# A change to a kernel

A Trainium2 kernel in raw Bass. Each change is traced through the code before it is run; then its result is given, and at the end why.

## The inputs

From the reference program:

~~~python
D_MODEL = 1024
BATCH = 1
SEQ = 256
DEPTH = 2
CTX_LEN = 256
GRID_W = 64
HEAD_DIM = 64
N_HEADS = 8
N_KV_HEADS = 2
GQA = N_HEADS // N_KV_HEADS
ATTN_WIDTH = N_HEADS * HEAD_DIM
KV_WIDTH = N_KV_HEADS * HEAD_DIM
WINDOW = 128
ATTN_BLOCK = 128
ATTN_SCALE = HEAD_DIM ** -0.5
ROPE_BASE = 10000.0
CONV_WIDTH = D_MODEL // 4
GM_WIDTH = D_MODEL // 4
GM_GROUPS = 4
GM_HEAD = GM_WIDTH // GM_GROUPS
CHUNK = 128
MIX_WIDTH = ATTN_WIDTH + CONV_WIDTH + GM_WIDTH
IN_WIDTH = ATTN_WIDTH + 2 * KV_WIDTH + 3 * CONV_WIDTH + 2 * GM_WIDTH
SPLIT_POINTS = (ATTN_WIDTH,
                ATTN_WIDTH + KV_WIDTH,
                ATTN_WIDTH + 2 * KV_WIDTH,
                ATTN_WIDTH + 2 * KV_WIDTH + CONV_WIDTH,
                ATTN_WIDTH + 2 * KV_WIDTH + 2 * CONV_WIDTH,
                ATTN_WIDTH + 2 * KV_WIDTH + 3 * CONV_WIDTH,
                ATTN_WIDTH + 2 * KV_WIDTH + 3 * CONV_WIDTH + GM_WIDTH)
N_GROUPS = 4
EXP_PER_GROUP = 8
TOP_K = 2
MOE_BLOCK = 128
def setup_inputs(seed=0):
    out = dict(first_inputs(seed))
    for name, value in second_inputs(seed + 1).items():
        if name != "x":
            out[name + "_2"] = value
    return out
def setup_inputs(seed=0):
    import zlib
    import numpy as np
    out = dict(_drawn_inputs(seed))
    spreads = {}
    factors = {'attn_sink': 8.0,
     'gm_bs': 5.396,
     'b_rg': 6.98,
     'b_re': 3.906,
     'swa_sinks_2': 8.0,
     'ssm_norm_w_2': 3.565,
     'norm_xq_w_2': 8.0,
     'norm_mem_w_2': 8.0}
    for name, (base, spread) in spreads.items():
        noise = np.random.default_rng([zlib.crc32(name.encode()), seed]).standard_normal(out[name].shape)
        drawn = base * np.exp(spread * noise) if base else spread * noise
        out[name] = __import__('jax').numpy.asarray(drawn.astype(out[name].dtype))
    for name, factor in factors.items():
        out[name] = (out[name] * factor).astype(out[name].dtype)
    return out
~~~

## The kernel

This version passes the check below. Parts that the changes do not touch are left out, as marked.

~~~python
from collections import defaultdict
from contextlib import ExitStack
import numpy as np
import concourse.bass as bass
from concourse import mybir
F32 = mybir.dt.float32
I32 = mybir.dt.int32
ALU = mybir.AluOpType
ACT = mybir.ActivationFunctionType
AX = mybir.AxisListType.X
P = 128
D = 1024
DC = D // P
DEPTH = 2
# ... lines 15 to 17 left out
E = 32
NG, EPG = 4, 8
# ... lines 20 to 23 left out
RING = 4
TILE = DC * 512
UNROLL = 4
OVERFLOW = tuple((2 * n - 1) // (P + 1) for n in (4 * P, 2 * P))
SLOT_BLOCKS = (8, 4)
XS_W = SLOT_BLOCKS[0] * P + P
NO_ROW = 4096
ADA_TILES = 12
IN2_TILES, OUT2_TILES, MEM_TILES = 12, 4, 5
STREAM = ("x0", "qb", "kb", "vb", "x1", "x2", "ga", "gb", "z0", "z1")
# ... lines 34 to 83 left out
def program(nc, d, ctx):
    def sb(name, shape, dt=F32):
        return ctx.enter_context(nc.sbuf_tensor(name, shape, dt))
    def sem(name):
        return ctx.enter_context(nc.semaphore(name))
    cst = sb("cst", [P, CONST_W])
    ring = sb("ring", [P, RING, DC, 512])
    S = sb("S", [P, 4, D])
# ... lines 92 to 94 left out
    lnB = sb("lnB", [P, 2, D])
# ... lines 96 to 100 left out
    wide = sb("wide", [P, E], I32)
# ... lines 102 to 106 left out
    ps = ctx.enter_context(nc.psum_tensor("ps", [P, 8, 512], F32))
    def const(name, w=P, off=0):
        return cst[:, _C[name] + off:_C[name] + off + w]
    ident = const("ident")
    iota = const("iota")
    class Carve:
        def __init__(self, start=0):
            self.at = start
        def __call__(self, *shape):
            n = int(np.prod(shape))
            v = scr[:, self.at:self.at + n]
            self.at += n
            assert self.at <= SCR, self.at
            if len(shape) == 2:
                v = v.rearrange("p (a b) -> p a b", a=shape[0])
            if len(shape) == 3:
                v = v.rearrange("p (a b c) -> p a b c", a=shape[0], b=shape[1])
            return v
    hT8 = hT[:, :].rearrange("p (c t) -> p c t", c=DC)
    hT16 = hT[:, :].rearrange("p (c t) -> p c t", c=16)
    xs_lo = hT[:, 0:3 * XS_W].rearrange("p (c t) -> p c t", c=3)
    cv = Carve()
# ... lines 129 to 132 left out
    cv = Carve(attn_end)
# ... lines 134 to 142 left out
    lnS = Carve(cv.at - 2056)(2, D)
    cv = Carve()
    xgT = cv(2, DC, 128)
    eb = cv(2, 512)
    gbuf = cv(2, 512)
    gT = cv(2, 4, 128)
    ysb = cv(2, D)
    xs_hi = cv(5, XS_W)
    wr = cv(DC, 36)
    rb = cv(36)
    mst = cv(ADA_TILES, P)
    cv = Carve()
    lg = cv(4, 36)
# ... lines 156 to 162 stand in the diff
    R = cv(2, 512).rearrange("p k (t e) -> p k t e", t=4)
    ov3 = cv(8, 32)
    ov4 = cv(8, 32)
    assert cv.at <= 3072, cv.at
    cv = Carve(3072)
    oh = cv(2, 4 * 32).rearrange("p k (t e) -> p k t e", t=4)
    t32 = cv(2, 4 * 32).rearrange("p k (t e) -> p k t e", t=4)
    rk = cv(160)
# ... lines 171 to 180 stand in the diff
    bo40 = cv(2, 4 * 40).rearrange("p k (t e) -> p k t e", t=4)
    u40 = cv(2, 4 * 40).rearrange("p k (t e) -> p k t e", t=4)
    un = cv(2, 4 * 32).rearrange("p k (t e) -> p k t e", t=4)
    tabf = cv(40)
    assert cv.at <= 7168, cv.at
    cv = Carve(8192)
    yg = [cv(2, D), cv(2, D)]
    cv = Carve(attn_end)
# ... lines 189 to 199 left out
    cv = Carve(attn_end)
# ... lines 201 to 212 left out
    memV = hb[:, 0:2, :].rearrange("p a (c t) -> p (a c) t", c=4)
# ... lines 214 to 235 left out
    mx = col(2)
# ... lines 237 to 243 left out
    rt = [col(4) for _ in range(12)]
    g4 = [col(16).rearrange("p (t g) -> p t g", t=4) for _ in range(3)]
# ... lines 246 to 266 left out
    memT_d = nc.dram_tensor("memT_scratch", (DEPTH, P, 2048), F32, kind="Internal").ap()
# ... lines 268 to 271 left out
    ring_full = [sem(f"ring_full{i}") for i in range(RING)]
    acc_full, acc_free = sem("acc_full"), sem("acc_free")
    av_full, av_free = sem("av_full"), sem("av_free")
    mem_rows, mem_norm, mem_out, mem_in = sem("mem_rows"), sem("mem_norm"), sem("mem_out"), sem("mem_in")
    kv_out = sem("kv_out")
# ... lines 277 to 288 left out
    ln1_in, ln2_in = sem("ln1_in"), sem("ln2_in")
    cols_ready, modc_ready = sem("cols_ready"), sem("modc_ready")
    mixed_out = sem("mixed_out")
    plan_ready, dest_ready = sem("plan_ready"), sem("dest_ready")
# ... lines 293 to 311 left out
    rows_T = sem("rows_T")
    xs_act, xs_dve = sem("xs_act"), sem("xs_dve")
    m_xc = sem("m_xc")
    m_h1, m_h3 = sem("m_h1"), sem("m_h3")
    m_e = sem("m_e")
    m_g = sem("m_g")
    m_gt, m_ge = sem("m_gt"), sem("m_ge")
    m_y, m_ye = sem("m_y"), sem("m_ye")
    m_yw = [sem("m_yw0"), sem("m_yw1")]
    tab_in, tab_out = sem("tab_in"), sem("tab_out")
    ov = [{n: sem(f"ov{l}_{n}") for n in ("w1_in", "w3_in", "w2_in", "rows_T", "h13",
# ... lines 323 to 329 left out
    def scb(n):
        return ps[:, 6 + n % 2, :]
# ... lines 332 to 345 left out
    blocks_before = [0, E]
    slot_blocks_before = [0, SLOT_BLOCKS[0]]
    released = {}
    for l in range(DEPTH):
# ... lines 350 to 355 stand in the diff
        return 16 * (6 * DEPTH + 7 * (l + 1))
    def rows_of(l):
        return 2 if l < DEPTH - 1 else 1
    def loads(l, n):
        return 16 * n * sum(rows_of(k) for k in range(l + 1))
    def memory_tile(g):
        flat = ring[:, g % RING, :, :].rearrange("p c n -> p (c n)")
# ... lines 363 to 366 left out
    def _(pe):
        T = defaultdict(int)
        mm = nc.tensor.matmul
# ... lines 370 to 389 left out
        def tile(g):
            pe.wait_ge(ring_full[g % RING], 16 * (g // RING + 1))
# ... lines 392 to 434 left out
        def gqa_score(qT, kT, lo, hi):
            def score(n, h):
                bank = sc_bank()
                o = HD * (h % 2)
                mm(bank[:, 0:hi(n) - lo(n)], qT[o:o + HD, h // 2, n * P:(n + 1) * P],
                   kT[o:o + HD, h // GQA, lo(n):hi(n)], start=True, stop=True).then_inc(sc_full, 1)
            return score
        for l in range(DEPTH):
# ... lines 443 to 490 left out
            if l == 0:
# ... lines 492 to 500 left out
                for t in range(nt):
                    queries(t)
                    if t == 0:
                        pe.wait_ge(mem_norm, 1)
                        nc.tensor.transpose(tp_bank()[:, 0:80], nmem_rows,
                                            ident[0:80, 0:80]).then_inc(tp_full, 1)
# ... lines 507 to 626 left out
            pe.wait_ge(mem_in, 16 * (2 * l + 1))
# ... lines 628 to 633 left out
            mm(bank[:, 0:E], const("ustrict"), chosen[:, 0:E], start=True, stop=True)
            for u in range(nt):
                mm(bank[:, (u + 1) * E:(nt + 1) * E], const("ones"), chosen[:, 0:(nt - u) * E], start=(u == 0),
                   stop=False)
            last = mm(bank[:, E:nt * E], const("ustrict"), chosen[:, E:nt * E], start=False, stop=True)
# ... lines 639 to 642 left out
            nb = SLOT_BLOCKS[0]
            for k in range(2):
                for t in range(nt):
                    last = mm(bank[:, 0:nb], R[:, k, t, :], bo[:, k, t, 0:nb],
                              start=(k == 0 and t == 0), stop=(k == 1 and t == nt - 1))
            last.then_inc(acc_full, 1)
            memory_keys(8 * DC - T["keys"])
            B0, G0 = blocks_before[l], baseM[l]
            pe.wait_ge(acc_free, T["acc"])
            pe.wait_ge(av_free, T["av"])
# ... lines 653 to 680 stand in the diff
                    for q in range(2 if not is_wide or cols > 512 else 1):
                        if not is_wide:
                            out = ps[64 * q:64 * q + 64, bank,
                                     0 if cols > 512 else half * q:half if cols > 512 else half * (q + 1)]
                            last = mm(out, lhs(c)[:, 0:64], w(c)[:, half * q:half * (q + 1)],
                                      start=(c == 0), stop=(c == n - 1))
                        elif cols > 512:
                            last = mm(ps[:, bank + q, :], lhs(c), w(c)[:, half * q:half * (q + 1)],
                                      start=(c == 0), stop=(c == n - 1))
                        else:
# ... lines 691 to 735 stand in the diff
            pe.wait_ge(dest_ready, l + 1)
            n_over = pe.value_load(ovid[0:1, 8:9], min_val=0, max_val=8)
            with pe.If(n_over > 0):
                with pe.Fori(0, OVERFLOW[l]) as j:
                    pe.wait_ge(o["rows_T"], j + 1)
                    pe.wait_ge(o["w1_in"], j * 16 + 16)
                    for c in range(DC):
                        mm(ps[:, 0, :], xgT[:, 0, c, :], ring[:, slots[0], c, :], start=(c == 0), stop=(c == DC - 1))
                    pe.wait_ge(o["w3_in"], j * 16 + 16)
                    for c in range(DC):
                        last = mm(ps[:, 2, :], xgT[:, 0, c, :], ring[:, slots[1], c, :], start=(c == 0),
                                  stop=(c == DC - 1))
                    last.then_inc(o["h13"], 1)
                    pe.wait_ge(o["gated"], j + 1)
                    for c in range(4):
                        last = nc.tensor.transpose(ps[:, 0, c * P:(c + 1) * P], gbuf[:, 0, c * P:(c + 1) * P], ident)
# ... lines 752 to 754 left out
                    w = ring[:, slots[2], :, :].rearrange("p (k n) x -> p k (n x)", n=2)
# ... lines 756 to 762 left out
            pe.wait_ge(mem_in, 16 * (2 * l + 2))
# ... lines 764 to 774 left out
        for l in range(DEPTH):
# ... lines 776 to 823 left out
            def running_sums():
                need("v", v_ready)
                bank = acc_bank()
                for t in range(NX):
                    mm(bank[:, 16 * t:16 * t + 16], const("uincl"), dta[:, t, :], start=True, stop=True)
                    mm(bank[:, 32 + 16 * t:48 + 16 * t], const("ones"), dta[:, t, :], start=True, stop=True)
                mm(bank[:, 64:72], const("uincl"), spf[:, 0, 0:8], start=True, stop=True)
                mm(bank[:, 72:80], const("ones"), spf[:, 0, 0:8], start=True, stop=False)
                mm(bank[:, 72:80], const("uincl"), spf[:, 1, 0:8], start=False, stop=True).then_inc(acc_full, 1)
            def fill_and_sums(i):
                if i == 8:
                    running_sums()
                if i == 12:
                    pe.wait_ge(sums_ready, l + 1)
                    nc.tensor.transpose(tp_bank()[0:80, 0:P], cs, ident).then_inc(tp_full, 1)
# ... lines 839 to 887 left out
            def carried(q):
                bank = acc_bank()
                mm(bank, xc[:, 10 + q, P:2 * P], stT[:, q, :], start=True, stop=True).then_inc(acc_full, 1)
# ... lines 891 to 971 left out
    def _(sp_):
# ... lines 973 to 978 left out
        def dense(src, n, g):
            for i in range(n):
                dst = slot(g + i)
                sp_.dma_start(dst, src(i)).then_inc(ring_full[(g + i) % RING], 16)
        for l in range(DEPTH):
# ... lines 984 to 987 left out
            if l == 0:
# ... lines 989 to 993 left out
                sp_.dma_start(lnB[:, :, :], d["mem_2"].rearrange("(t p) n -> p t n", p=P)).then_inc(mem_rows, 16)
# ... lines 995 to 1005 left out
            G0, B0 = baseM[l], blocks_before[l]
            dense(lambda i: d["moe"][l][i], 3 * UNROLL, G0)
            with sp_.Fori(0, E // UNROLL - 1) as i:
                for j in range(3 * UNROLL):
                    q = j - RING
                    s = (m_h1, m_h3, m_y)[q % 3]
                    sp_.wait_ge(s, i * UNROLL + (B0 + UNROLL + q // 3 + 1))
                    sp_.dma_start(ring[:, (G0 + j) % RING, :, :].rearrange("p c n -> p (c n)"),
                                  d["moe"][l][i * (3 * UNROLL) + (3 * UNROLL + j)]).then_inc(ring_full[(G0 + j) % RING], 16)
            o = ov[l]
            sp_.wait_ge(dest_ready, l + 1)
            n_over = sp_.value_load(ovid[0:1, 8:9], min_val=0, max_val=8)
            with sp_.If(n_over > 0):
                sp_.wait_ge(m_y, B0 + E)
# ... lines 1020 to 1028 left out
        for l in range(DEPTH):
# ... lines 1030 to 1033 left out
            sp_.wait_ge(kv_out, 16 * 2 * DEPTH)
            sp_.dma_start(dst, kv_d[l]).then_inc(ring_full[at % RING], 16)
# ... lines 1036 to 1041 left out
    def _(pool):
        T = defaultdict(int)
        def load(dst, src, s):
            pool.dma_start(dst, src).then_inc(s, 16)
# ... lines 1046 to 1056 left out
        for l in range(DEPTH):
# ... lines 1058 to 1080 left out
            def to_all(dst, k, r, s):
                load(dst, mod_d[l, r:r + 1, k * D:(k + 1) * D].to_broadcast([P, D]), s)
            rows_to_memory(GATE_ROWS)
            for r in range(nr):
                to_all(lnB[:, r, :] if l == 0 else modB[:, 2, :], 2, r, gate_in)
# ... lines 1086 to 1090 left out
            if l == 0:
                bias_rows(1, slice(4, ADA_TILES))
            pool.wait_ge(mixed_out, l + 1)
            load(lnS[:, 0, :], d["ln1_g"][l:l + 1, :].to_broadcast([P, D]), ln1_in)
            load(lnS[:, 1, :], d["ln1_b"][l:l + 1, :].to_broadcast([P, D]), ln1_in)
            load(memT.rearrange("p c t -> p (c t)"), memT_d[l], mem_in)
            for t in range(nt):
                T["h2"] += 1
                pool.wait_ge(tok_ready, T["h2"])
                pool.dma_start(tok_d[t * P:(t + 1) * P, :], hb[:, t, :]).then_inc(tok_out, 16)
                T["to"] += 16
# ... lines 1102 to 1120 stand in the diff
                                        y[:, h * 512:(h + 1) * 512], None, bounds_check=4 * nt * P - 1,
                                        oob_is_err=False).then_inc(s, 16)
            pool.wait_ge(dest_ready, l + 1)
            for b in range(E):
# ... lines 1125 to 1130 stand in the diff
            n_over = pool.value_load(ovid[0:1, 8:9], min_val=0, max_val=8)
            with pool.If(n_over > 0):
                for j in range(OVERFLOW[l]):
                    pool.wait_ge(o["y_copied"], j + 1)
                    for h in range(2):
                        rows_to_tokens(E + j, ysb[:, 0, :], h, o["y_out"])
                    pool.wait_ge(o["y_out"], 32 * (j + 1))
            pool.wait_ge(m_xc, B0 + l + E + 1)
# ... lines 1139 to 1144 left out
        def mixer_params(l):
            load(snk, d["swa_sinks_2"][l:l + 1, :].to_broadcast([P, NH]), par_in)
            load(bfd[:, 0:8], d["b_forget_2"][l:l + 1, :].to_broadcast([P, 8]), par_in)
            load(bfd[:, 8:24], d["dt_bias_2"][l:l + 1, :].to_broadcast([P, 16]), par_in)
            load(aneg, d["a_log_2"][l:l + 1, :].to_broadcast([P, 16]), par_in)
            load(dskip, d["d_skip_2"][l:l + 1, :].to_broadcast([P, 16]), par_in)
# ... lines 1151 to 1167 left out
    def _(act):
        T = defaultdict(int)
        A = nc.scalar.activation
        def copy_turned(out, n, scale=None):
# ... lines 1172 to 1174 left out
            A(out, src, ACT.Copy, scale=1.0 if scale is None else scale).then_inc(tp_free, 1)
# ... lines 1176 to 1197 left out
        for l in range(DEPTH):
            nt = 4 if l < DEPTH - 1 else NX
            if l == 0:
                act.wait_ge(c_in, 16)
                A(ce, cact[:, :, :], ACT.Exp, scale=-1.0).then_inc(c_exp, 1)
# ... lines 1203 to 1217 left out
            if l == 0:
# ... lines 1219 to 1230 left out
                for k in range(DEPTH):
                    act.dma_start(memT_d[k], modB[:, 2 * k:2 * k + 2, :].rearrange("p a b -> p (a b)")).then_inc(mem_out, 16)
# ... lines 1233 to 1249 left out
            def memory_out(dst):
                act.wait_ge(sc_full, T["sc"] + 1)
                A(dst, scb(T["sc"]), ACT.Copy).then_inc(sc_free, 1)
                T["sc"] += 1
            def keys_out(k):
                memory_out(keys_new[:, k * 512:(k + 1) * 512])
# ... lines 1256 to 1263 left out
            for_dve(lambda: A(g4[0][:, 0:nt, :], g4[0][:, 0:nt, :], ACT.Exp))
            for_dve(lambda: A(rt[4][:, 0:nt], rt[4][:, 0:nt], ACT.Exp))
            keys_out(2)
            keys_out(3)
# ... lines 1268 to 1295 stand in the diff
            n_over = act.value_load(ovid[0:1, 8:9], min_val=0, max_val=8)
            with act.If(n_over > 0):
                with act.Fori(0, OVERFLOW[l]) as j:
                    expert_tokens(0, bass.ds(j + E, 1), o["rows_T"])
                    act.wait_ge(o["h13"], j + 1)
                    A(eb[:, 0, :], ps[:, 0, :], ACT.Silu).then_inc(o["silu"], 1)
                    act.wait_ge(o["gated_turned"], j + 1)
                    A(gT[:, 0, :, :], ps[:, 0, :].rearrange("p (c x) -> p c x", c=4),
                      ACT.Copy).then_inc(o["gated_T"], 1)
            def values_out(k):
                memory_out(values[:, (k % 2) * D + k // 2 * 512:(k % 2) * D + k // 2 * 512 + 512])
# ... lines 1307 to 1313 left out
            act.dma_start(kv_d[l][:, 2048:4096], values).then_inc(kv_out, 16)
# ... lines 1315 to 1329 left out
        def weighted_stream(t, k, n, l):
            for c in (0, 4):
                weighted(0, c, t, k, l)
            A(squares, S[:, t, :], ACT.Square, accum_out=nrm[:, n, t:t + 1]).then_inc(act_to_dve, 1)
            root(n, t)
        def sums_to_memory(l):
            T["tp"] += 1
            act.wait_ge(tp_full, T["tp"])
            A(sum_rows, tpb(T["tp"] - 1)[0:80, 0:P], ACT.Copy).then_inc(tp_free, 1)
# ... lines 1339 to 1351 left out
        for l in range(DEPTH):
# ... lines 1353 to 1366 left out
            A(esk, esk, ACT.Copy).then_inc(act_to_dve, 1)
# ... lines 1368 to 1388 left out
    def _(dve):
        T = defaultdict(int)
        V = nc.vector
        def step(ins):
            T["dve"] += 1
            ins.then_inc(dve_step, 1)
            dve.wait_ge(dve_step, T["dve"])
        def go(ins):
            T["dve"] += 1
            ins.then_inc(dve_step, 1)
        def done():
# ... lines 1400 to 1404 left out
        def tt(out, a, b, op):
            return V.tensor_tensor(out, a, b, op)
        def ts(out, a, s1, s2, op0, op1=None):
            if op1 is None:
                return V.tensor_scalar(out, a, s1, None, op0)
            return V.tensor_scalar(out, a, s1, s2, op0, op1)
        def stt(out, a, s, b, op0, op1):
            return V.scalar_tensor_tensor(out=out, in0=a, scalar=s, in1=b, op0=op0, op1=op1)
# ... lines 1413 to 1418 left out
        def by_act(ins=None):
            if ins is None:
                ins = V.tensor_copy(mx[:, 1:2], mx[:, 0:1])
            ins.then_inc(dve_to_act, 1)
            T["a2d"] += 1
            dve.wait_ge(act_to_dve, T["a2d"])
# ... lines 1425 to 1512 left out
        def ask(ins):
            ins.then_inc(dve_to_act, 1)
            T["a2d"] += 1
        def answer():
            dve.wait_ge(act_to_dve, T["a2d"])
# ... lines 1518 to 1548 left out
        for l in range(DEPTH):
# ... lines 1550 to 1630 left out
            else:
# ... lines 1632 to 1639 left out
                dve.wait_ge(kv_out, 16 * 2)
# ... lines 1641 to 1710 left out
            def beside_last(i):
# ... lines 1712 to 1730 left out
                if i == 3:
                    dve.wait_ge(ln2_in, 32)
# ... lines 1733 to 1782 left out
            def bc(v, n):
                return v[:, 0:nt].unsqueeze(2).to_broadcast([P, nt, n])
            def io(n):
                return iota[:, 0:n].unsqueeze(1).to_broadcast([P, nt, n])
            def first_max(out, val, m, tmp, tmp1, n):
                step(V.tensor_reduce(m[:, 0:nt], val, AX, ALU.max))
                step(tt(tmp, val, bc(m, n), ALU.is_equal))
                step(stt(tmp, tmp, -64.0, io(n), ALU.mult, ALU.add))
                step(V.tensor_reduce(tmp1[:, 0:nt], tmp, AX, ALU.min))
                step(tt(out, tmp, bc(tmp1, n), ALU.is_equal))
            gl = lg[:, 0:nt, 0:4]
            ohg = g4[1][:, 0:nt, :]
            first_max(ohg, gl, rt[0], g4[2][:, 0:nt, :], rt[1], NG)
            step(ts(g4[2][:, 0:nt, :], ohg, 1e30, -1e30, ALU.mult, ALU.add))
            for t in range(nt):
                go(tt(em[:, t, :].rearrange("p (g e) -> p g e", g=NG),
                      lg[:, t, 4:36].rearrange("p (g e) -> p g e", g=NG),
                      g4[2][:, t, :].unsqueeze(2).to_broadcast([P, NG, EPG]), ALU.add))
            done()
            emv, ta = em[:, 0:nt, :], t32[:, 0, 0:nt, :]
            oh1, oh2 = oh[:, 0, 0:nt, :], oh[:, 1, 0:nt, :]
            first_max(oh1, emv, rt[2], ta, rt[1], E)
            step(stt(emv, oh1, -2e30, emv, ALU.mult, ALU.add))
# ... lines 1806 to 1830 stand in the diff
                return v.unsqueeze(3).to_broadcast([P, 2, nt, n])
            def io2(n):
                return iota[:, 0:n].unsqueeze(1).unsqueeze(1).to_broadcast([P, 2, nt, n])
            r, q, e, x, w_, at, row = (v[:, :, 0:nt] for v in rp[0:7])
            step(tt(tav, both(rs[:, 0:nt, :]), ohv, ALU.mult))
# ... lines 1836 to 1838 left out
            step(tt(gev, per_row(w_, 9), io2(9), ALU.is_ge))
            step(tt(bov, gev[:, :, :, 0:8], gev[:, :, :, 1:9], ALU.subtract))
            step(V.tensor_reduce(row, gev[:, :, :, 1:9], AX, ALU.add))
            step(stt(row, row, -float(P), at, ALU.mult, ALU.add))
            step(tt(R[:, :, 0:nt, :], io2(P), per_row(row, P), ALU.is_equal))
            tell(tt(bov, bov, both(const("tokid", nt).unsqueeze(2).to_broadcast([P, nt, 8])), ALU.mult), v_ready)
            nb = SLOT_BLOCKS[0]
# ... lines 1846 to 1857 stand in the diff
                step(V.reciprocal(rt[6][:, 0:nt], rt[6][:, 0:nt]))
                step(tt(gates[:, 0, 0:nt], rt[6][:, 0:nt], rt[5][:, 0:nt], ALU.mult))
                step(tt(gates[:, 1, 0:nt], gates[:, 0, 0:nt], rt[4][:, 0:nt], ALU.mult))
            def overflow_plan():
                step(ts(nov, cnt, float(P + 1), None, ALU.is_ge))
                for m in (2, 3):
# ... lines 1864 to 1872 stand in the diff
                step(tt(ov4, upto.unsqueeze(1).to_broadcast([P, no, E]), jb, ALU.is_gt))
                step(tt(ov3, ov3, ov4, ALU.mult))
                step(tt(ov4, ov3, ovs.unsqueeze(1).to_broadcast([P, no, E]), ALU.mult))
                step(V.tensor_reduce(ov1, ov4, AX, ALU.add))
                step(stt(ov1, iota[:, 0:no], float(P), ov1, ALU.mult, ALU.add))
                step(ts(ov1, ov1, float(P), float(SLOT_BLOCKS[l] * P), ALU.add, ALU.min))
                step(V.tensor_copy(starts[:, E:E + no], ov1))
                step(tt(ov3, ov3, iota[:, 0:E].unsqueeze(1).to_broadcast([P, no, E]), ALU.mult))
                step(V.tensor_reduce(ov1, ov3, AX, ALU.add))
                step(V.tensor_copy(ovid[:, 0:8], ov1))
                step(V.tensor_copy(ovid[:, 8:9], upto[:, E - 1:E]))
            def of_expert(out, table):
                step(tt(tav, both(table), ohv, ALU.mult))
                step(V.tensor_reduce(out, tav, AX, ALU.add))
            bov40, u40v, unv, R0v = (v[:, :, 0:nt, :] for v in (bo40, u40, un, R0))
            def table_part(k):
                if k == 0:
                    of_expert(r, rkv)
                    step(ts(q, r, float(P), None, ALU.is_ge))
                    step(ts(w_, q, -1.0, 1.0, ALU.mult, ALU.add))
                if k == 1:
                    step(tt(bov40[:, :, :, 0:E], ohv, per_row(w_, E), ALU.mult))
                    for m in (2, 3):
                        step(ts(w_, r, float(m * P), None, ALU.is_ge))
                        step(tt(q, q, w_, ALU.add))
                if k == 2:
                    of_expert(x, ovx.unsqueeze(1).to_broadcast([P, nt, E]))
                if k == 3:
                    step(stt(r, q, -float(P), r, ALU.mult, ALU.add))
                    step(tt(x, x, q, ALU.add))
                    step(ts(q, q, 1.0, None, ALU.min))
                    step(tt(x, x, q, ALU.mult))
                    step(tt(bov40[:, :, :, E:E + 8], per_row(x, 8),
                            iota[:, 1:9].unsqueeze(1).unsqueeze(1).to_broadcast([P, 2, nt, 8]), ALU.is_equal))
                if k == 4:
                    for j in range(2):
                        step(ts(e[:, j, :], const("tokid", nt), 4.0, float(2 * j - NO_ROW), ALU.mult, ALU.add))
                    step(tt(u40v, bov40, per_row(e, E + 8), ALU.mult))
                if k == 5:
                    step(tt(unv, u40v[:, :, :, 0:E], bov40[:, :, :, 0:E], ALU.add))
                    step(tt(unv, unv, nar.unsqueeze(1).unsqueeze(1).to_broadcast([P, 2, nt, E]), ALU.mult))
                if k == 6:
# ... lines 1915 to 1921 stand in the diff
                tell(V.tensor_copy(ytab[:, 1, :], tabf), dest_ready)
            B0, K0 = blocks_before[l], slot_blocks_before[l]
# ... lines 1924 to 1955 stand in the diff
                dve.wait_ge(m_yw[p], 32 * ((B0 + E) // 2) + 16)
            with dve.If(n_over > 0):
                with dve.Fori(0, OVERFLOW[l]) as j:
                    dve.wait_ge(o["silu"], j + 1)
                    tt(gbuf[:, 0, :], ps[:, 2, :], eb[:, 0, :], ALU.mult).then_inc(o["gated"], 1)
                    dve.wait_ge(o["y"], j + 1)
                    V.tensor_copy(ysb[:, 0, :].rearrange("p (n x) -> p n x", n=2),
                                  ps[:, 6:8, :]).then_inc(o["y_copied"], 1)
                    dve.wait_ge(o["y_out"], j * 32 + 32)
            dve.wait_ge(last_in, loads(l, 1))
            for t in range(2):
                combine(l, t)
                if l == DEPTH - 1:
                    dve.wait_ge(ln2_in, 32 * DEPTH)
                    tell(affine(t, lnB[:, 0, :], lnB[:, 1, :]), h_ready)
            if l == DEPTH - 1:
                tell(V.tensor_copy(mx[:, 1:2], mx[:, 0:1]), phase)
                dve.wait_ge(kv_out, 16 * 2 * DEPTH)
        for l in range(DEPTH):
# ... lines 1975 to 1982 left out
            def take(k):
                bank, what, part = acc_job(), STREAM[k // 2], k % 2
# ... lines 1985 to 2257 left out
~~~

## The check

Each version is built for the chip and then run in the instruction-level simulator with its race detector on. The run must end, and the outputs must be finite and agree with the reference within bounds. A version can fail by a data race, a semaphore race, a deadlock, NaN or inf, wrong values, a read of memory that it has not written, or a refusal by the build. The simulator fills memory that was never written with NaN and refuses most reads of bytes that still belong to an earlier tile.

## Change 1, to the kernel above

~~~diff
--- before.py
+++ after.py
@@ -156,7 +156,7 @@
     em = cv(4, 32)
     mem_ = cv(4, 32)
     rs = cv(4, 32)
-    sums = [cv(64), cv(64)]
+    sums = [cv(2, 64), cv(2, 64)]
     ovs = cv(32)
     ge = cv(2, 36).rearrange("p k (t e) -> p k t e", t=4)
     bo = cv(2, 32).rearrange("p k (t e) -> p k t e", t=4)
@@ -171,10 +171,13 @@
     nov = cv(32)
     wid = cv(32)
     ovx = cv(32)
-    startf = cv(32)
+    pr = cv(2, E)
+    first = cv(2, E)
+    ovb = cv(32)
+    moved = cv(32)
     nar = cv(32)
     assert cv.at <= 4096, cv.at
-    keys_new = Carve(4096)(2048)
+    keys_new = lnB[:, :, :].rearrange("p a b -> p (a b)")
     memT = Carve(8192)(DC, 256)
     cv = Carve(5120)
     R0 = cv(2, 512).rearrange("p k (t e) -> p k t e", t=4)
@@ -350,6 +353,11 @@
         for b in range(E):
             for k, s in enumerate((m_h1, m_h3, m_y)):
                 released[baseM[l] + 3 * b + k] = (s, blocks_before[l] + b + 1)
+    def blocks_beside(l, u):
+        return range(1, 2) if u == 0 else range(2 * u, min(2 * u + 2, SLOT_BLOCKS[l]))
+    def block_banks(k):
+        u = k // 2
+        return (4, 5) if k < 2 or k % 2 == 0 else (1 - u % 2, 3 - u % 2)
     def par_a(l):
         return 16 * 6 * (l + 1)
     def par_b(l):
@@ -653,28 +661,29 @@
             pe.wait_ge(tp_free, T["tp"])
             pe.wait_ge(sc_free, T["sc"])
             K0 = slot_blocks_before[l]
-            for k in range(SLOT_BLOCKS[l]):
+            def turn_block(k):
                 pe.wait_ge(rows_in[k % 4], 16 * (K0 // 4 + k // 4 + 1))
-                if k >= 2:
-                    pe.wait_ge(xs_act, K0 + k - 1)
-                    pe.wait_ge(xs_dve, 2 * (K0 + k - 1))
-                for j in range(3):
-                    for i in range(3 if j < 2 else 2):
-                        c = 3 * j + i
-                        last = nc.tensor.transpose(ps[:, 4 * (k % 2) + j, i * P:(i + 1) * P],
+                for j, bank in enumerate(block_banks(k)):
+                    for i in range(4):
+                        c = 4 * j + i
+                        last = nc.tensor.transpose(ps[:, bank, i * P:(i + 1) * P],
                                                    hb[:, k % 4, c * P:(c + 1) * P], ident)
                     last.then_inc(rows_T, 1)
-            pe.wait_ge(xs_act, K0 + SLOT_BLOCKS[l])
-            pe.wait_ge(xs_dve, 2 * (K0 + SLOT_BLOCKS[l]))
-            pe.wait_ge(tab_in, l + 1)
-            table = ps[:, 5, :]
-            pairs = [(k, t) for k in range(2) for t in range(nt)]
-            mm(table[:, 0:E + 8], R0[:, 0, 0, :], u40[:, 0, 0, :], start=True, stop=False)
-            for k, t in pairs:
-                mm(table[64:P, 0:E], R0[:, k, t, 0:64], un[:, k, t, :], start=False, stop=False)
-            for k, t in pairs[1:]:
-                last = mm(table[:, 0:E + 8], R0[:, k, t, :], u40[:, k, t, :], start=False, stop=(k, t) == pairs[-1])
-            last.then_inc(tab_out, 1)
+            def blocks_taken(n):
+                pe.wait_ge(xs_act, K0 + n)
+                pe.wait_ge(xs_dve, 2 * (K0 + n))
+            def output_table():
+                pe.wait_ge(tab_in, l + 1)
+                table = ps[:, 3, :]
+                pairs = [(k, t) for k in range(2) for t in range(nt)]
+                mm(table[:, 0:E + 8], R0[:, 0, 0, :], u40[:, 0, 0, :], start=True, stop=False)
+                for k, t in pairs:
+                    mm(table[64:P, 0:E], R0[:, k, t, 0:64], un[:, k, t, :], start=False, stop=False)
+                for k, t in pairs[1:]:
+                    last = mm(table[:, 0:E + 8], R0[:, k, t, :], u40[:, k, t, :], start=False,
+                              stop=(k, t) == pairs[-1])
+                last.then_inc(tab_out, 1)
+            turn_block(0)
             def products(bank, w, n, cols, lhs, is_wide):
                 half = cols // 2
                 for c in range(n):
@@ -691,45 +700,60 @@
                             last = mm(ps[:, bank, :], lhs(c), w(c), start=(c == 0), stop=(c == n - 1))
                 return last
             pe.wait_ge(plan_ready, l + 1)
-            with pe.Fori(0, E // UNROLL) as i:
+            def expert(u, i, peeled):
+                p = u % 2
+                def moe_tile(k):
+                    q = G0 + 3 * u + k
+                    pe.wait_ge(ring_full[q % RING], i * 48 + 16 * (q // RING + 1))
+                    return ring[:, q % RING, :, :]
+                b = i * UNROLL + (B0 + u)
+                if peeled and u > 0:
+                    pe.wait_ge(dest_ready, l + 1)
+                    blocks_taken(blocks_beside(l, u - 1).stop if blocks_beside(l, u - 1) else SLOT_BLOCKS[l])
+                pe.wait_ge(m_xc, i * UNROLL + (B0 + l + u + 1))
+                w = (moe_tile(0), moe_tile(1))
+                is_wide = pe.value_load(wide[0:1, bass.ds(i * UNROLL + u, 1)], min_val=0, max_val=1)
+                def up(flag):
+                    for k, (bank, done) in enumerate(((p, m_h1), (2 + p, m_h3))):
+                        products(bank, lambda c: w[k][:, c, :], DC, 512, lambda c: xgT[:, p, c, :],
+                                 flag).then_inc(done, 1)
+                with pe.If(is_wide > 0):
+                    up(True)
+                with pe.Else():
+                    up(False)
+                if peeled:
+                    for k in blocks_beside(l, u):
+                        if k < 2 or k % 2 == 0:
+                            blocks_taken(k)
+                        turn_block(k)
+                    if u == 0:
+                        output_table()
+                pe.wait_ge(m_g, b + 1)
+                w2_ = moe_tile(2).rearrange("p (k n) x -> p k (n x)", n=2)
+                def down(flag):
+                    for c in range(4):
+                        bank, o = p + 2 * (c // 2), (c % 2) * P
+                        if flag:
+                            last = nc.tensor.transpose(ps[:, bank, o:o + P],
+                                                       gbuf[:, p, c * P:(c + 1) * P], ident)
+                        else:
+                            r = slice(64 * (c // 2), 64 * (c // 2) + 64)
+                            last = nc.tensor.transpose(ps[:, bank, o:o + 64],
+                                                       gbuf[r, p, c * P:(c + 1) * P], ident[r, r])
+                    last.then_inc(m_gt, 1)
+                    pe.wait_ge(m_ge, b + 1)
+                    products(6, lambda c: w2_[:, c, :], 4, D, lambda c: gT[:, p, c, :],
+                             flag).then_inc(m_y, 1)
+                with pe.If(is_wide > 0):
+                    down(True)
+                with pe.Else():
+                    down(False)
+            for u in range(UNROLL):
+                expert(u, 0, True)
+            blocks_taken(SLOT_BLOCKS[l])
+            with pe.Fori(1, E // UNROLL) as i:
                 for u in range(UNROLL):
-                    p = u % 2
-                    def moe_tile(k):
-                        q = G0 + 3 * u + k
-                        pe.wait_ge(ring_full[q % RING], i * 48 + 16 * (q // RING + 1))
-                        return ring[:, q % RING, :, :]
-                    b = i * UNROLL + (B0 + u)
-                    pe.wait_ge(m_xc, i * UNROLL + (B0 + l + u + 1))
-                    w = (moe_tile(0), moe_tile(1))
-                    is_wide = pe.value_load(wide[0:1, bass.ds(i * UNROLL + u, 1)], min_val=0, max_val=1)
-                    def up(flag):
-                        for k, (bank, done) in enumerate(((p, m_h1), (2 + p, m_h3))):
-                            products(bank, lambda c: w[k][:, c, :], DC, 512, lambda c: xgT[:, p, c, :],
-                                     flag).then_inc(done, 1)
-                    with pe.If(is_wide > 0):
-                        up(True)
-                    with pe.Else():
-                        up(False)
-                    pe.wait_ge(m_g, b + 1)
-                    w2_ = moe_tile(2).rearrange("p (k n) x -> p k (n x)", n=2)
-                    def down(flag):
-                        for c in range(4):
-                            bank, o = p + 2 * (c // 2), (c % 2) * P
-                            if flag:
-                                last = nc.tensor.transpose(ps[:, bank, o:o + P],
-                                                           gbuf[:, p, c * P:(c + 1) * P], ident)
-                            else:
-                                r = slice(64 * (c // 2), 64 * (c // 2) + 64)
-                                last = nc.tensor.transpose(ps[:, bank, o:o + 64],
-                                                           gbuf[r, p, c * P:(c + 1) * P], ident[r, r])
-                        last.then_inc(m_gt, 1)
-                        pe.wait_ge(m_ge, b + 1)
-                        products(6, lambda c: w2_[:, c, :], 4, D, lambda c: gT[:, p, c, :],
-                                 flag).then_inc(m_y, 1)
-                    with pe.If(is_wide > 0):
-                        down(True)
-                    with pe.Else():
-                        down(False)
+                    expert(u, i, False)
             pe.wait_ge(m_ye, B0 + E)
             o = ov[l]
             slots = [(G0 + 3 * E + k) % RING for k in range(3)]
@@ -1102,19 +1126,20 @@
             pool.wait_ge(mod_used, l + 1)
             for r in range(nr):
                 to_all(modB[:, r, :], 5, r, last_in)
-            load(lnB[:, 0, :], d["ln2_g"][l:l + 1, :].to_broadcast([P, D]), ln2_in)
-            load(lnB[:, 1, :], d["ln2_b"][l:l + 1, :].to_broadcast([P, D]), ln2_in)
             pool.wait_ge(tok_out, T["to"])
             pool.wait_ge(idx_ready, l + 1)
             B0, K0 = blocks_before[l], slot_blocks_before[l]
-            for k in range(SLOT_BLOCKS[l]):
+            def gather(k):
                 if k >= 4:
-                    pool.wait_ge(rows_T, 3 * (K0 + k - 3))
+                    pool.wait_ge(rows_T, 2 * (K0 + k - 3))
                 pool.indirect_dma_start(hb[:, k % 4, :], None, tok_d,
                                         bass.IndirectOffsetOnAxis(ap=slot_tok[:, k:k + 1], axis=0)
                                         ).then_inc(rows_in[k % 4], 16)
-            pool.wait_ge(rows_T, 3 * (K0 + SLOT_BLOCKS[l]))
-            load(memV.rearrange("p c t -> p (c t)"), memT_d[l], mem_in)
+            for k in range(min(6, SLOT_BLOCKS[l])):
+                gather(k)
+            pool.wait_ge(kv_out, 16 * (2 * l + 1))
+            load(lnB[:, 0, :], d["ln2_g"][l:l + 1, :].to_broadcast([P, D]), ln2_in)
+            load(lnB[:, 1, :], d["ln2_b"][l:l + 1, :].to_broadcast([P, D]), ln2_in)
             halves = ys_d.rearrange("r (h n) -> (r h) n", h=2)
             def rows_to_tokens(b, y, h, s):
                 pool.indirect_dma_start(halves, bass.IndirectOffsetOnAxis(ap=ytab[:, h, b:b + 1], axis=0),
@@ -1125,6 +1150,12 @@
                 pool.wait_ge(m_ye, B0 + b + 1)
                 for h in range(2):
                     rows_to_tokens(b, ysb[:, b % 2, :], h, m_yw[b % 2])
+                if b == 0:
+                    for k in range(6, SLOT_BLOCKS[l]):
+                        gather(k)
+                if b == UNROLL - 1:
+                    pool.wait_ge(rows_T, 2 * (K0 + SLOT_BLOCKS[l]))
+                    load(memV.rearrange("p c t -> p (c t)"), memT_d[l], mem_in)
             for p in range(2):
                 pool.wait_ge(m_yw[p], 32 * ((B0 + E) // 2) + 16)
             o = ov[l]
@@ -1268,28 +1299,42 @@
             act.wait_ge(sc_free, T["sc"])
             act.dma_start(kv_d[l][:, 0:2048], keys_new).then_inc(kv_out, 16)
             B0, K0 = blocks_before[l], slot_blocks_before[l]
-            for k in range(SLOT_BLOCKS[l]):
-                act.wait_ge(rows_T, 3 * (K0 + k) + 1)
-                A(xs_lo[:, :, k * P:(k + 1) * P], ps[:, 4 * (k % 2), 0:384].rearrange("p (c x) -> p c x", c=3),
-                  ACT.Copy).then_inc(xs_act, 1)
-            act.wait_ge(xs_act, K0 + SLOT_BLOCKS[l])
-            act.wait_ge(xs_dve, 2 * (K0 + SLOT_BLOCKS[l]))
+            def take_block(k):
+                act.wait_ge(rows_T, 2 * (K0 + k) + 1)
+                A(xs_lo[:, :, k * P:(k + 1) * P],
+                  ps[:, block_banks(k)[0], 0:384].rearrange("p (c x) -> p c x", c=3), ACT.Copy).then_inc(xs_act, 1)
+            def blocks_taken(n):
+                act.wait_ge(xs_act, K0 + n)
+                act.wait_ge(xs_dve, 2 * (K0 + n))
             def expert_tokens(p, index, done):
                 at = act.value_load(starts[0:1, index], min_val=0, max_val=SLOT_BLOCKS[l] * P)
                 A(xgT[:, p, 0:3, :], xs_lo[:, :, bass.ds(at, P)], ACT.Copy)
                 A(xgT[:, p, 3:8, :], xs_hi[:, :, bass.ds(at, P)], ACT.Copy).then_inc(done, 1)
+            def gated_out(p, b):
+                act.wait_ge(m_gt, b + 1)
+                A(gT[:, p, :, :].rearrange("p (b c) x -> p b (c x)", b=2), ps[:, p:p + 3:2, 0:256],
+                  ACT.Copy).then_inc(m_ge, 1)
+            take_block(0)
+            blocks_taken(1)
             act.wait_ge(plan_ready, l + 1)
             expert_tokens(0, slice(0, 1), m_xc)
-            with act.Fori(0, E // UNROLL) as i:
+            for u in range(UNROLL):
+                p = u % 2
+                act.wait_ge(m_h1, B0 + u + 1)
+                A(eb[:, p, :], ps[:, p, :], ACT.Silu).then_inc(m_e, 1)
+                for k in blocks_beside(l, u):
+                    take_block(k)
+                gated_out(p, B0 + u)
+                blocks_taken(blocks_beside(l, u).stop if blocks_beside(l, u) else SLOT_BLOCKS[l])
+                expert_tokens(1 - p, slice(u + 1, u + 2), m_xc)
+            with act.Fori(1, E // UNROLL) as i:
                 for u in range(UNROLL):
                     p = u % 2
                     b = i * UNROLL + (B0 + u)
                     act.wait_ge(m_h1, b + 1)
                     A(eb[:, p, :], ps[:, p, :], ACT.Silu).then_inc(m_e, 1)
                     expert_tokens(1 - p, bass.ds(i * UNROLL + u + 1, 1), m_xc)
-                    act.wait_ge(m_gt, b + 1)
-                    A(gT[:, p, :, :].rearrange("p (b c) x -> p b (c x)", b=2), ps[:, p:p + 3:2, 0:256],
-                      ACT.Copy).then_inc(m_ge, 1)
+                    gated_out(p, b)
             o = ov[l]
             act.wait_ge(m_xc, B0 + l + E + 1)
             act.wait_ge(dest_ready, l + 1)
@@ -1806,25 +1851,33 @@
             first_max(oh2, emv, rt[3], ta, rt[1], E)
             tell(tt(mem_[:, 0:nt, :], oh1, oh2, ALU.add), v_ready)
             for a in sums:
-                go(V.memset(a[:, 0:32], 0.0))
+                go(V.memset(a[:, :, 0:32], 0.0))
             done()
-            def running_sum(x):
-                a, b = sums
-                step(V.tensor_copy(a[:, 32:64], x))
+            def running_sums(x):
+                n = x.shape[1]
+                a, b = (v[:, 0:n, :] for v in sums)
+                step(V.tensor_copy(a[:, :, 32:64], x))
                 k = 1
                 while k < E:
-                    step(tt(b[:, 32:64], a[:, 32:64], a[:, 32 - k:64 - k], ALU.add))
+                    step(tt(b[:, :, 32:64], a[:, :, 32:64], a[:, :, 32 - k:64 - k], ALU.add))
                     a, b = b, a
                     k *= 2
-                return a[:, 32:64]
+                return a[:, :, 32:64]
             ohv, tav = oh[:, :, 0:nt, :], t32[:, :, 0:nt, :]
             bank = acc_job()
             step(V.tensor_copy(rk[:, 4 * E:5 * E], bank[:, nt * E:(nt + 1) * E]))
             read(V.tensor_copy(rk[:, 0:nt * E], bank[:, 0:nt * E]))
             cnt = rk[:, 4 * E:5 * E]
             rkv = rk[:, 0:nt * E].rearrange("p (t e) -> p t e", t=nt)
-            step(tt(startf, running_sum(cnt), cnt, ALU.subtract))
-            step(tt(rs[:, 0:nt, :], rkv, startf.unsqueeze(1).to_broadcast([P, nt, E]), ALU.add))
+            step(ts(pr[:, 0, :], cnt, float(P), None, ALU.min))
+            step(tt(pr[:, 1, :], cnt, pr[:, 0, :], ALU.subtract))
+            upto = running_sums(pr)
+            step(tt(first, upto, pr, ALU.subtract))
+            step(ts(ovb, first[:, 1, :], upto[:, 0, E - 1:E], -float(P), ALU.add, ALU.add))
+            step(tt(moved, ovb, first[:, 0, :], ALU.subtract))
+            step(stt(rs[:, 0:nt, :], rkv, float(P), moved.unsqueeze(1).to_broadcast([P, nt, E]), ALU.is_ge, ALU.mult))
+            step(tt(rs[:, 0:nt, :], rs[:, 0:nt, :], rkv, ALU.add))
+            step(tt(rs[:, 0:nt, :], rs[:, 0:nt, :], first[:, 0, :].unsqueeze(1).to_broadcast([P, nt, E]), ALU.add))
             def both(v):
                 return v.unsqueeze(1).to_broadcast([P, 2, nt, v.shape[-1]])
             def per_row(v, n):
@@ -1846,12 +1899,16 @@
             bank = acc_job()
             read(V.tensor_copy(slot_tok[:, 0:nb], bank[:, 0:nb]))
             tell(V.tensor_copy(mx[:, 1:2], mx[:, 0:1]), idx_ready)
-            step(V.tensor_copy(starts[:, 0:E], startf))
+            step(V.tensor_copy(starts[:, 0:E], first[:, 0, :]))
             step(ts(wid, cnt, 65.0, None, ALU.is_ge))
             tell(V.tensor_copy(wide[:, :], wid), plan_ready)
+            def ask_gate_exps():
+                step(tt(g4[0][:, 0:nt, :], gl, bc(rt[0], NG), ALU.subtract))
+                ask(V.tensor_copy(mx[:, 1:2], mx[:, 0:1]))
+                step(tt(rt[4][:, 0:nt], rt[3][:, 0:nt], rt[2][:, 0:nt], ALU.subtract))
+                ask(V.tensor_copy(mx[:, 1:2], mx[:, 0:1]))
             def gate_values():
-                by_act(tt(g4[0][:, 0:nt, :], gl, bc(rt[0], NG), ALU.subtract))
-                by_act(tt(rt[4][:, 0:nt], rt[3][:, 0:nt], rt[2][:, 0:nt], ALU.subtract))
+                answer()
                 step(V.tensor_reduce(rt[5][:, 0:nt], g4[0][:, 0:nt, :], AX, ALU.add))
                 step(V.reciprocal(rt[5][:, 0:nt], rt[5][:, 0:nt]))
                 step(ts(rt[6][:, 0:nt], rt[4][:, 0:nt], 1.0, None, ALU.add))
@@ -1864,9 +1921,9 @@
                     step(ts(nar, cnt, float(m * P + 1), None, ALU.is_ge))
                     step(tt(nov, nov, nar, ALU.add))
                 step(ts(nar, wid, -1.0, 1.0, ALU.mult, ALU.add))
-                upto = running_sum(nov)
+                upto = running_sums(nov.unsqueeze(1))[:, 0, :]
                 step(tt(ovx, upto, nov, ALU.subtract))
-                step(stt(ovs, ovx, -float(P), startf, ALU.mult, ALU.add))
+                step(stt(ovs, ovx, -float(P), ovb, ALU.mult, ALU.add))
                 no = 8
                 jb = iota[:, 0:no].unsqueeze(2).to_broadcast([P, no, E])
                 step(tt(ov3, ovx.unsqueeze(1).to_broadcast([P, no, E]), jb, ALU.is_le))
@@ -1915,7 +1972,7 @@
                     tell(tt(R0v, io2(P), per_row(r, P), ALU.is_equal), tab_in)
             def rows_of_outputs():
                 dve.wait_ge(tab_out, l + 1)
-                step(ts(tabf, ps[:, 5, 0:E + 8], float(NO_ROW), None, ALU.add))
+                step(ts(tabf, ps[:, 3, 0:E + 8], float(NO_ROW), None, ALU.add))
                 step(V.tensor_copy(ytab[:, 0, :], tabf))
                 step(ts(tabf, tabf, 1.0, None, ALU.add))
                 step(stt(tabf[:, 0:E], nar, float(NO_ROW), tabf[:, 0:E], ALU.mult, ALU.add))
@@ -1924,32 +1981,42 @@
             end = SLOT_BLOCKS[l] * P
             T["sc"] += 8
             T["sc_free"] += 8
-            gate_values()
+            ask_gate_exps()
             overflow_plan()
             dve.wait_ge(sc_full, T["sc"] - 4)
             go(V.memset(xs_hi[:, :, end:end + P], 0.0))
             go(V.memset(xs_lo[:, :, end:end + P], 0.0))
             done()
-            for k in range(SLOT_BLOCKS[l]):
-                for j, n in ((1, 3), (2, 2)):
-                    dve.wait_ge(rows_T, 3 * (K0 + k) + j + 1)
-                    V.tensor_copy(xs_hi[:, 3 * j - 3:3 * j - 3 + n, k * P:(k + 1) * P],
-                                  ps[:, 4 * (k % 2) + j, 0:n * P].rearrange("p (c x) -> p c x", c=n)).then_inc(xs_dve, 1)
-                if k == 0:
-                    dve.wait_ge(kv_out, 16 * (2 * l + 1))
-                for part in range(7 * k // SLOT_BLOCKS[l], 7 * (k + 1) // SLOT_BLOCKS[l]):
-                    table_part(part)
-            rows_of_outputs()
-            with dve.Fori(0, E // UNROLL) as i:
+            def take_block(k):
+                (lo, hi), c = block_banks(k), slice(k * P, (k + 1) * P)
+                dve.wait_ge(rows_T, 2 * (K0 + k) + 1)
+                V.tensor_copy(xs_hi[:, 0, c], ps[:, lo, 384:512]).then_inc(xs_dve, 1)
+                dve.wait_ge(rows_T, 2 * (K0 + k) + 2)
+                V.tensor_copy(xs_hi[:, 1:5, c], ps[:, hi, :].rearrange("p (c x) -> p c x", c=4)).then_inc(xs_dve, 1)
+            def gated(p, b):
+                dve.wait_ge(m_e, b + 1)
+                dve.wait_ge(m_h3, b + 1)
+                tt(gbuf[:, p, :], ps[:, 2 + p, :], eb[:, p, :], ALU.mult).then_inc(m_g, 1)
+            def outputs(p, b, written):
+                dve.wait_ge(m_y, b + 1)
+                dve.wait_ge(m_yw[p], written)
+                V.tensor_copy(ysb[:, p, :].rearrange("p (n x) -> p n x", n=2), ps[:, 6:8, :]).then_inc(m_ye, 1)
+            take_block(0)
+            for part in range(7):
+                table_part(part)
+            for u in range(UNROLL):
+                gated(u % 2, B0 + u)
+                for k in blocks_beside(l, u):
+                    take_block(k)
+                if u == 0:
+                    rows_of_outputs()
+                outputs(u % 2, B0 + u, 32 * ((B0 + u) // 2) + 16)
+                if u == 1:
+                    gate_values()
+            with dve.Fori(1, E // UNROLL) as i:
                 for u in range(UNROLL):
-                    p = u % 2
-                    b = i * UNROLL + (B0 + u)
-                    dve.wait_ge(m_e, b + 1)
-                    dve.wait_ge(m_h3, b + 1)
-                    tt(gbuf[:, p, :], ps[:, 2 + p, :], eb[:, p, :], ALU.mult).then_inc(m_g, 1)
-                    dve.wait_ge(m_y, b + 1)
-                    dve.wait_ge(m_yw[p], i * 64 + (32 * ((B0 + u) // 2) + 16))
-                    V.tensor_copy(ysb[:, p, :].rearrange("p (n x) -> p n x", n=2), ps[:, 6:8, :]).then_inc(m_ye, 1)
+                    gated(u % 2, i * UNROLL + (B0 + u))
+                    outputs(u % 2, i * UNROLL + (B0 + u), i * 64 + (32 * ((B0 + u) // 2) + 16))
             o = ov[l]
             n_over = dve.value_load(ovid[0:1, 8:9], min_val=0, max_val=8)
             for p in range(2):
~~~

### Trace

1. Diff, in order.
- `sums` becomes two [P,2,64] carves. `startf` gives way to `pr`, `first`, `ovb`, `moved`. `keys_new` moves from scratch 4096 to `lnB`.
- `blocks_beside` and `block_banks` are new.
- PE: block turning uses two banks per block, the table moves from bank 5 to bank 3, experts 0..3 are peeled, and the loop is `Fori(1, 8)`.
- Pool: the `ln2` loads follow a `kv_out` wait, gathers 6 and 7 follow b=0, and the `memV` load follows b=3.
- ACT: `take_block`, `gated_out`, peeled experts.
- DVE: segmented prefix sums, new `rs` and `ovs`, split gate exponents, table parts after block 0, peeled experts.

2. Space, in words. First carve: lg 144, em 272, mem_ 400, rs 528, sums 784, ovs 816, ge 888, bo 952, R 1976, ov3 2232, ov4 2488, under 3072. Second: oh 3328, t32 3584, rk 3744, nov 3776, wid 3808, ovx 3840, pr 3904, first 3968, ovb 4000, moved 4032, nar 4064. Both asserts hold.

3. Prefix sums. `n = x.shape[1]` is 2 for `pr` and 1 for `nov.unsqueeze(1)`. Shifts 1, 2, 4, 8, 16 read the zero half, which the memset of `a[:, :, 0:32]` fills in both buffers. `upto` is read for `first` and `ovb` before the next call overwrites it. Operands are F32 in SBUF, and the pointer scalar `upto[:, 0, E - 1:E]` is [P,1].

4. Row values. Rank below 128 gives first0 + rank. Otherwise `moved` adds ovb - first0, giving first1 + total0 - 128 + rank. Overflow job j starts at 128j + ovb - 128*ovx + 128 = total0 + first1 + 128(j-ovx). For rank 128 in job 0 of its expert both give total0 + first1. The layouts agree.

5. Is a block ready when an expert reads it? first0 of expert e is at most 128e, so it needs blocks 0..e. Expert 0: `blocks_taken(1)`. Expert 1: count 2. Expert 2: count 4. Expert 3: 6 at l=0, and all 4 at l=1, where `blocks_beside(1,2)` is `range(4,4)`. Expert 4: all blocks. The largest start, 1024, reads the zeroed tail.

6. PE banks. Blocks 0, 1, 2, 4, 6 use (4,5), block 3 (0,2), block 5 (1,3), block 7 (0,2). Expert 1 uses 1 and 3, so block 3 is disjoint, and expert 0's transposes in 0 and 2 were read before its `m_ge`. Expert 2 rewrites 0 and 2 after `blocks_taken(4)`. Block 5 sits beside expert 2, and expert 3 waits for 6. Block 7 is followed by `blocks_taken(SLOT_BLOCKS[l])`. Blocks 1, 2, 4 and 6 wait `blocks_taken(k)` before reusing 4 and 5. The table in bank 3 is read before `dest_ready`, on which expert 1 waits. No PE write meets a reader.

7. Shared bank reads. ACT reads `ps[:, block_banks(k)[0], 0:384]` and DVE reads `ps[:, lo, 384:512]`, both released by `rows_T` at 2(K0+k)+1. Nothing orders them, and they share a bank and all quadrants. The Trainium skill's PSUM page says two engines reading one bank × quadrant together raises `PSUM_COLLISION` on the chip. The old code gave ACT and DVE separate banks here. The check, however, is a simulator with a race detector; the columns are disjoint and neither access writes. Whether it flags two reads is not printed. This remains open as the main risk.

8. Scratch overlays. xgT is 0..2048, eb 2048..3072, gbuf 3072..4096, gT 4096..5120, ysb 5120..7168. ACT fills xgT[0] after `blocks_taken(1)`, whose `xs_dve` comes after DVE's `overflow_plan`, so em, rs, ovs and ov3/ov4 are finished with. Later table parts read oh, t32, rk, ovx and nar at 3072..4064. gbuf[0] is written by DVE only after all seven parts. nar (4032..4064) lies in gbuf[1], and `rows_of_outputs` runs at u=0 before `gated(1, ...)`. gT starts at 4096, past nar. ysb[0] covers R0, which PE has read by `tab_out`. tabf ends at 7080 in ysb[1], written at u=1. The columns behind `rp` are defined in lines left out.

9. Semaphores and progress. At u=0 PE does up, turns block 1 after `blocks_taken(1)`, then waits `tab_in`; DVE sent it before `gated(0, ...)`. DVE then takes block 1 and waits `tab_out`. ACT takes block 1 and waits `m_gt`, which needs `m_g`, already sent. Pool gather 4 needs block 0 turned and gather 5 block 1, both before any output. Gathers 6 and 7 need blocks 2 and 3, turned beside expert 1, which needs nothing from them. PE turns 6 and 7 at u=3. At b=3 Pool waits for rows_T 16, then refills hb 0:2. At l=1 K0=8, and the final count is 24. No cycle.

10. `keys_new` in `lnB`. ACT's DMA reads it, and Pool waits `kv_out` at 16(2l+1), i.e. 16 and 48. Can the values DMA meet that count? It is issued after ACT's experts, which depend on outputs that Pool scatters after its wait, so no. Earlier lnB readers include those of the gate rows at l=0 and of layer 0's `ln2` rows via `ln2_in` 32. Key products wait on `mem_in`, loaded after `mixed_out`; the exact order against the gate readers lies partly in omitted lines. The removed DVE wait guarded R0 against the old keys at 4096..6144, which no longer overlap.

11. Gate exponents. Two `ask` calls each follow a `step`, ACT serves them in order, and `answer()` waits for the second count; no `a2d` change lies between. gl in scratch is read before block 0, hence before xgT is written.

12. Weighing. Addresses, counts and bank reuse by PE all close. The riskiest new access is the pair of reads in step 7: unordered, but without a write, and over disjoint columns. The riskiest write, xgT[0] over planning scratch, is closed by `blocks_taken(1)`. A pass is expected; if it fails, the likeliest failure is a bank conflict between ACT and DVE on the low bank of block 0.

Verdict before the run: it passes the check (chance of passing: 66 in 100).

### Result

The version failed with a data race.

~~~text
PsumBankConflict: PSUM bank conflict (core 0): Activation READ(ps) and the earlier DVE READ(ps) both use PSUM bank 4, partitions 0-31, and nothing orders them: the earlier instruction is DVE instruction #447 and engine Activation is only synchronized with DVE instructions through #418.
Prior Instruction I-11320 : DVE TensorCopy wait:S[rows_T]>=1 out=[dt.float32@scr_set+7168:[[14900, 128], [1, 128]]] in=[dt.float32@ps_set+2432:[[4096, 128], [1, 128]]]  update:S[xs_dve]++1
Current Instruction I-8798 : ACT Activation wait:S[rows_T]>=1 out=[dt.float32@hT_set:[[4096, 128], [1152, 3], [1, 128]]] in=[dt.float32@ps_set+2048:[[4096, 128], [1, 384]], 0, 1, 0] func=ActivationFunctionType.Copy  update:S[xs_act]++1
~~~

## Trying a fix

Step 7 of the trace found this fault. The message's DVE TensorCopy is `ps[:, lo, 384:512]` of block 0 and its Activation is `ps[:, block_banks(k)[0], 0:384]`, both in bank 4 and gated only by `rows_T`. Every block needs these two reads ordered, in banks 0 and 1 too.

~~~diff
--- before.py
+++ after.py
@@ -1990,8 +1990,8 @@
             def take_block(k):
                 (lo, hi), c = block_banks(k), slice(k * P, (k + 1) * P)
-                dve.wait_ge(rows_T, 2 * (K0 + k) + 1)
-                V.tensor_copy(xs_hi[:, 0, c], ps[:, lo, 384:512]).then_inc(xs_dve, 1)
                 dve.wait_ge(rows_T, 2 * (K0 + k) + 2)
                 V.tensor_copy(xs_hi[:, 1:5, c], ps[:, hi, :].rearrange("p (c x) -> p c x", c=4)).then_inc(xs_dve, 1)
+                dve.wait_ge(xs_act, K0 + k + 1)
+                V.tensor_copy(xs_hi[:, 0, c], ps[:, lo, 384:512]).then_inc(xs_dve, 1)
             def gated(p, b):
                 dve.wait_ge(m_e, b + 1)
~~~

DVE now reads the high bank first and the low bank only after `xs_act` shows ACT's read of that block complete. `xs_dve` still rises by two per block. ACT reaches each `take_block` needing at most DVE work issued earlier, so no cycle appears; the count K0 + k + 1 also holds at l=1. PE still waits for both counts before reuse. The remaining risk is a fault hidden so far, chiefly around `keys_new` in `lnB` or the peeled experts. Chance of passing: 80 in 100.

The patched version passed the check.

The run confirms that the added wait orders the two low-bank reads and that no further fault stops the simulator's check; it was not run on a chip. The patch cures the fault for every block, since the wait stands in DVE's `take_block`. It gives up the overlap of the two low-bank reads, and DVE's low copy no longer starts at the first `rows_T` increment. The printed expert code needs no such wait.

## Why change 1 failed

The deciding rule comes from the Trainium skill's page on PSUM: any two of the engines need an order on one bank and quadrant, reads against reads and disjoint columns included. Before the change ACT read bank `4 * (k % 2)` and DVE the next two, so no wait between them was needed. A chip would be exposed too: when such reads overlap, the page gives error 1004 and mostly wrong data for the readers.

The trace in hindsight. Step 7 found the exact pair and kept it as the main risk, but did not call it a fault: "the columns are disjoint and neither access writes. Whether it flags two reads is not printed." The page cited there already counts such reads as a collision, and both lines run on block 0 with no wait between the engines, so the missing order is certain from the code.

Step 12 weighed the pair down for the same reason and forecast a pass, although it named the right place for a failure. Step 6, "No PE write meets a reader", looked only at PE against readers. The space sums of step 2, the start arithmetic of step 4 and the counts of step 9 hold, and the patched version keeps all of them.

To carry over. When a change repacks PSUM data into fewer banks, list for each bank every engine that reads it as well as every engine that writes it. Two engines on one bank and quadrant whose accesses nothing orders, neither directly nor through another engine, are a fault even if both only read disjoint columns.
